# A change to a kernel

A Trainium2 kernel in Tile for eight cores. Each change is traced through the code before it is run; then its result is given, and at the end why.

## The inputs

From the reference program:

~~~python
D_MODEL = 2048
BATCH = 1
SEQ = 256
DEPTH = 1
D_CONV = D_MODEL // 2
CONV_WIDTH = 3
N_HEADS = 16
N_KV_HEADS = 4
HEAD_DIM = 64
D_ATTN = N_HEADS * HEAD_DIM
D_KV = N_KV_HEADS * HEAD_DIM
WINDOW = 128
BLOCK = 128
ROPE_THETA = 10000.0
N_BRANCH = 2
D_FF = 5632
EPS = 1e-6
SPLIT_SIZES = (D_CONV, D_CONV, D_CONV, D_ATTN, D_KV, D_KV, D_MODEL, D_MODEL)
SPLIT_POINTS = tuple(int(p) for p in np.cumsum(SPLIT_SIZES)[:-1])
D_IN_PROJ = int(sum(SPLIT_SIZES))
kernel_name = "hybrid_gated_shortconv_swa_convffn"
_drawn_inputs = setup_float32
def setup_float32(seed: int = 0) -> dict:
    key = jax.random.key(0)
    ks = jax.random.split(key, 16)
    f32 = jnp.float32
    def nrm(k, shape, fan_in):
        return jax.random.normal(k, shape, f32) * (fan_in ** -0.5)
    x = jax.random.normal(ks[0], (BATCH, SEQ, D_MODEL), f32)
    return {
        "x": x,
        "norm_mix_g": 1.0 + 0.02 * jax.random.normal(ks[1], (DEPTH, D_MODEL), f32),
        "w_in": nrm(ks[2], (DEPTH, D_MODEL, D_IN_PROJ), D_MODEL),
        "b_gate": 0.02 * jax.random.normal(ks[3], (DEPTH, N_BRANCH * D_MODEL), f32),
        "conv_a_w": nrm(ks[4], (DEPTH, CONV_WIDTH, D_CONV), CONV_WIDTH),
        "w_out_a": nrm(ks[5], (DEPTH, D_CONV, D_MODEL), D_CONV),
        "sink_logits": 0.5 * jax.random.normal(ks[6], (DEPTH, N_HEADS), f32),
        "w_o_attn": nrm(ks[7], (DEPTH, D_ATTN, D_MODEL), D_ATTN),
        "w_mix_out": nrm(ks[8], (DEPTH, D_MODEL, D_MODEL), D_MODEL),
        "norm_ffn_g": 1.0 + 0.02 * jax.random.normal(ks[9], (DEPTH, D_MODEL), f32),
        "ffn_w_up": nrm(ks[10], (DEPTH, D_MODEL, 2 * D_FF), D_MODEL),
        "ffn_conv_w": nrm(ks[11], (DEPTH, CONV_WIDTH, 2 * D_FF), CONV_WIDTH),
        "ffn_conv_b": 0.02 * jax.random.normal(ks[12], (DEPTH, 2 * D_FF), f32),
        "ffn_w_down": nrm(ks[13], (DEPTH, D_FF, D_MODEL), D_FF),
        "norm_final_g": 1.0 + 0.02 * jax.random.normal(ks[14], (D_MODEL,), f32),
    }
def setup_float32(seed=0):
    import zlib
    import numpy as np
    out = dict(_drawn_inputs(seed))
    spreads = {}
    factors = {'norm_mix_g': 2.88,
     'b_gate': 8.0,
     'sink_logits': 64.0,
     'norm_ffn_g': 12.908,
     'ffn_conv_b': 13.439,
     'norm_final_g': 7.759}
    for name, (base, spread) in spreads.items():
        noise = np.random.default_rng([zlib.crc32(name.encode()), seed]).standard_normal(out[name].shape)
        drawn = base * np.exp(spread * noise) if base else spread * noise
        out[name] = __import__('jax').numpy.asarray(drawn.astype(out[name].dtype))
    for name, factor in factors.items():
        out[name] = (out[name] * factor).astype(out[name].dtype)
    return out
def setup_inputs():
    return {k: jnp.asarray(v).astype(jnp.bfloat16) for k, v in setup_float32(0).items()}
~~~

## The kernel

This version passes the check below. Parts that the changes do not touch are left out, as marked.

~~~python
import numpy as np
import ml_dtypes
from concourse import mybir, bass
from concourse.libnrt import get_dma_mask_from_physical, logical_to_physical_core_id, PhysicalAddress
F32 = mybir.dt.float32
BF = mybir.dt.bfloat16
OP = mybir.AluOpType
AF = mybir.ActivationFunctionType
AX = mybir.AxisListType
RG = [list(range(8))]
P = 128
T = 256
EPS = 1e-6
FF = 5632
FC = 704
def input_shard_spec():
    c = ("core_a", "core_b", "hbm")
    return {
        "w_out_a": (None, None, c),
        "w_o_attn": (None, None, c),
        "w_mix_out": (None, None, c),
        "ffn_w_down": (None, None, c),
        "norm_ffn_g": (None, c),
        "norm_final_g": (c,),
        "conv_a_w": (None, None, c),
        "sink_logits": (None, c),
    }
def _consts():
    ident = np.eye(P, dtype=np.float32)
# ... lines 30 to 44 left out
def kernel(tc, ins, outs):
    nc = tc.nc
    PE, DVE, ACT, POOL, SP = nc.tensor, nc.vector, nc.scalar, nc.gpsimd, nc.sync
    out = outs[0][0]
    x = ins["x"][0].rearrange("(h p) d -> p h d", p=P)
    win = ins["w_in"][0].rearrange("(k p) n -> p k n", p=P)
# ... lines 51 to 58 left out
    def sync_dep(a, b):
        tc.add_manual_dep(
            a.ins, b.ins.name,
            mybir.DependencyInfo(mybir.DependencyClass.Sync, mybir.DependencyReason.DATA),
            reason="pace",
        )
# ... lines 65 to 71 left out
    ):
        z_1 = rp.tile([P, 2, T], BF, name="z_1")
        z_2 = rp.tile([P, 2, T], BF, name="z_2")
        kv = rp.tile([P, T], BF, name="kv")
        r_conv = rp.tile([P, 8, T], BF, name="r_conv")
        r_att = rp.tile([P, 8, T], BF, name="r_att")
        r_m = [rp.tile([P, 8, T], BF, name=f"r_m{j}") for j in range(2)]
        r_h = [rp.tile([P, 8, T], BF, name=f"r_h{j}") for j in range(2)]
        r_ss = rp.tile([P, 8, 2], F32, name="r_ss")
        r_act = [rp.tile([P, 8, T], BF, name=f"r_act{i}") for i in range(5)]
        r_a5 = rp.tile([64, 8, T], BF, name="r_a5")
        r_f = [rp.tile([P, 8, T], BF, name=f"r_f{i}") for i in range(2)]
        r_fs = [rp.tile([P, 8, 1], F32, name=f"r_fs{i}") for i in range(2)]
# ... lines 85 to 88 left out
        ):
            sem_i = iter(cc.sems)
            def bcast(dst, src):
                s = next(sem_i)
                inc = cc.remote_dma_broadcast_einops(dst[:], src, remote_sem=s, repeat="R p f -> S p R f")
                cc.wait_inc(s, inc, acquire=[dst[:]])
            def pair_swap(dst_of, src_own, src_peer):
                s = next(sem_i)
                for arm in tc.SwitchCoreId([mybir.EngineType.Pool], n=256):
                    r = arm.logical % 8
                    me = arm.pa.phys
                    other = logical_to_physical_core_id(arm.logical - r + (r ^ 1), arm.node_id_4, trn_type="TRN2")
                    mask = get_dma_mask_from_physical(me, other)
                    tr = []
                    for who, half, src in ((other, 0x00ff, src_peer(r % 2)), (me, 0xff00, src_own(r % 2))):
                        pa_ = PhysicalAddress.from_phys(who)
                        tr.append(bass.RemoteDMATransfer(
                            dma_engine_mask=mask & half, src=src,
                            dsts=[bass.Dst(dst_of(r % 2), rid=pa_.rid, pnc=pa_.pnc, write_sem=s.sem)],
                        ))
                    cc.remote_dma_fused(tr)
                return s
            xt = sp.tile([P, 2, 2048], BF, name="xt", tag="xt")
            ident = sp.tile([P, P], BF, name="ident")
            prow_g = sp.tile([16, P], BF, name="prow_g")
            prow = sp.tile([9, P], BF, name="prow")
            dum = sp.tile([P, 512], BF, name="dum", tag="hhi")
            DVE.memset(dum[:], 0.0)
            def warm(n):
                ps = pm.tile([P, 512], F32, name="warm_ps", tag="m")
                for _ in range(n):
                    PE.matmul(ps[:], dum[:, 0:P], dum[:], start=True, stop=True)
            warm(6)
            def xload(c):
                ACT.dma_start(out=xt[:, :, 512 * c:512 * c + 512], in_=x[:, :, 512 * c:512 * c + 512])
            xload(0)
            ACT.dma_start(out=ident[:], in_=ident_d[:])
            for c in range(1, 4):
                xload(c)
            POOL.dma_start(out=prow_g[:], in_=ins["norm_mix_g"][0].rearrange("(k p) -> k p", p=P))
            mhalf = sp.tile([P, 2], F32, name="mhalf")
            POOL.memset(mhalf[:], -0.5)
            cvp = sp.tile([P, T + 2], F32, name="cvp")
            POOL.memset(cvp[:], 0.0)
            spid = SP.partition_id()
            w_1 = wp.tile([P, 16, T], BF, name="w_1", tag="w_1")
            off1 = (spid // 2) * 256 + (spid % 2) * 2048 + 1024
            wdmas = []
            for c in range(4):
                wdmas.append(SP.dma_start(out=w_1[:, 4 * c:4 * c + 4], in_=win[:, 4 * c:4 * c + 4, bass.ds(off1, 256)]))
            def wload(dst, src, after=None):
                d = SP.dma_start(out=dst, in_=src)
                sync_dep(d, wdmas[-2])
                if after is not None:
                    sync_dep(d, after)
                wdmas.append(d)
                return d
            w_kv = wp.tile([P, 16, 64], BF, name="w_kv", tag="w_kv")
            wload(w_kv[:], win[:, :, bass.ds((spid // 2) * 64 + (spid % 2) * 256 + 4096, 64)])
            w_2 = wp.tile([P, 16, T], BF, name="w_2", tag="w_2")
            off2 = (spid // 2) * 256 - (spid % 2) * 2048 + 2048
            cst = sp.tile([P, 1152], BF, name="cst")
            for c in range(2):
                wload(w_2[:, 8 * c:8 * c + 8], win[:, 8 * c:8 * c + 8, bass.ds(off2, 256)])
                if c == 0:
                    SP.dma_start(out=cst[:], in_=const_d[:])
            snk = sp.tile([P, 2], BF, name="snk")
            SP.dma_start(out=snk[:], in_=ins["sink_logits"][0].partition_broadcast(P))
            SP.dma_start(out=prow[0:2, :], in_=ins["norm_ffn_g"][0].rearrange("(k p) -> k p", p=P))
            SP.dma_start(out=prow[6:9, :], in_=ins["conv_a_w"][0])
            for a in range(2):
                SP.dma_start(
                    out=prow[2 + 2 * a:4 + 2 * a, :],
                    in_=ins["b_gate"][0, bass.ds(spid * 256 + 2048 * a, 256)].rearrange("(k p) -> k p", p=P),
                )
            rot = cst[:, 0:128]
# ... lines 165 to 167 left out
            xo = sp.tile([P, 2, T], BF, name="xo", tag="xo")
            w_g = [wp.tile([P, 16, T], BF, name=f"w_g{a}", tag=f"w_g{a}") for a in range(2)]
            def gload(a, kh, after=None):
                wload(w_g[a][:, 8 * kh:8 * kh + 8], win[:, 8 * kh:8 * kh + 8, bass.ds(spid * 256 + 4608 + 2048 * a, 256)], after)
            w_oa = wp.tile([P, 8, T], BF, name="w_oa", tag="w_oa")
            w_ob = wp.tile([P, 8, T], BF, name="w_ob", tag="w_ob")
            w_mx = wp.tile([P, 16, T], BF, name="w_mx")
            w_u = wp.tile([P, 2, 16, FC], BF, name="w_u")
            gfb = sp.tile([P, T], BF, name="gfb")
            def uload(a, kh, lo, hi, after=None):
                wload(
                    w_u[:, a, 8 * kh:8 * kh + 8, lo:hi],
                    wup[:, 8 * kh:8 * kh + 8, bass.ds(spid * FC + FF * a + lo, hi - lo)], after,
                )
            ss = sp.tile([P, 2, 4], F32, name="ss")
            xT = sp.tile([P, 16, T], BF, name="xT", tag="xT")
            prm = sp.tile([P, 25], F32, name="prm")
            prmg_ps = pm.tile([P, 16], BF, name="prmg_ps", tag="m")
            acc1 = [pa.tile([P, 512], F32, name="acc", tag="acc")[:, 0:T] for _ in range(2)]
            for c in range(4):
                tps = pm.tile([P, 4, T], BF, name="tps", tag="m")
# ... lines 189 to 198 left out
                for h in range(2):
                    junk = tp.tile([P, 512], BF, name="junk", tag="t")
                    ACT.activation(out=junk[:], in_=xt[:, h, 512 * c:512 * c + 512], func=AF.Square, accum_out=ss[:, h, c:c + 1])
                if c > 0:
                    for j in range(2):
                        for k in range(4 * c - 4, 4 * c):
                            PE.matmul(acc1[j], w_1[:, k, j * P:(j + 1) * P], xT[:, k, :], start=(k == 0), stop=False)
            for j in range(2):
                for k in range(12, 16):
                    PE.matmul(acc1[j], w_1[:, k, j * P:(j + 1) * P], xT[:, k, :], start=False, stop=(k == 15))
            s_1 = sp.tile([P, 2, T], BF, name="s_1", tag="hlo")
            for j in range(2):
                cp1 = ACT.copy(out=s_1[:, j, :], in_=acc1[j])
            gload(0, 0, cp1)
            sem_1 = pair_swap(lambda p_: z_1[:, p_], lambda p_: s_1[:, p_], lambda p_: s_1[:, 1 - p_])
            def rstd_from(ss_ap, nm):
                s2 = sp.tile([P, 2], F32, name=nm + "_s")
                DVE.tensor_reduce(out=s2[:], in_=ss_ap, axis=AX.X, op=OP.add)
                s3 = sp.tile([P, 2], F32, name=nm + "_t")
                DVE.tensor_scalar(out=s3[:], in0=s2[:], scalar1=1.0 / 2048, scalar2=EPS, op0=OP.mult, op1=OP.add)
                r = sp.tile([P, 2], F32, name=nm)
                POOL.tensor_tensor(out=r[:], in0=s3[:], in1=mhalf[:], op=OP.pow)
                return r
            identf = sp.tile([P, P], F32, name="identf")
            DVE.tensor_copy(out=identf[:], in_=ident[:])
            def bc_rows(r, nm):
                ps = pm.tile([P, T], F32, name=nm + "_ps", tag="m")
                for h in range(2):
                    PE.matmul(ps[:, h * P:(h + 1) * P], r[:, h:h + 1].to_broadcast([P, P]), identf[:], start=True, stop=True)
                return ps
            rstd = rstd_from(ss[:], "rstd1")
            def proj(w, lo=0, m=P):
                ps = pa.tile([P, 512], F32, name="acc", tag="acc")[:, 0:T]
                for k in range(16):
                    PE.matmul(ps[0:m, :], w[:, k, lo:lo + m], xT[:, k, :], start=(k == 0), stop=(k == 15))
                return ps
            kv_ps = proj(w_kv, 0, 64)
            s_kv = sp.tile([64, T], BF, name="s_kv")
            cpk = ACT.copy(out=s_kv[:], in_=kv_ps[0:64])
            gload(0, 1, cpk)
            wload(w_oa[:], woa)
            sem_kv = pair_swap(lambda p_: kv[64 * p_:64 * p_ + 64], lambda p_: s_kv[:], lambda p_: s_kv[:])
            acc2 = [pa.tile([P, 512], F32, name="acc", tag="acc")[:, 0:T] for _ in range(2)]
            def unit2(j, klo, khi):
                for k in range(klo, khi):
                    PE.matmul(acc2[j], w_2[:, k, j * P:(j + 1) * P], xT[:, k, :], start=(k == 0), stop=(k == 15))
            s_2 = sp.tile([P, 2, T], BF, name="s_2")
            unit2(0, 0, 16)
            rb_ps = bc_rows(rstd, "rb")
            rb = sp.tile([P, T], F32, name="rb", tag="rb")
            DVE.tensor_copy(out=rb[:], in_=rb_ps[:])
            cosr = sp.tile([P, T], F32, name="cosr", tag="cosr")
            sinr = sp.tile([P, T], F32, name="sinr", tag="sinr")
            DVE.tensor_tensor(out=cosr[:], in0=cosT, in1=rb[:], op=OP.mult)
            DVE.tensor_tensor(out=sinr[:], in0=sinT, in1=rb[:], op=OP.mult)
            rb2 = sp.tile([P, T], F32, name="rb2", tag="rb2")
            ACT.activation(out=rb2[:], in_=rb_ps[:], func=AF.Square)
            ACT.copy(out=s_2[:, 0, :], in_=acc2[0])
            cc.wait_inc(sem_1, 16, acquire=[z_1[:]])
            c_z = z_1[:, 0]
            q_z = z_1[:, 1]
            rq_ps = pm.tile([P, T], F32, name="rq_ps", tag="m")
            PE.matmul(rq_ps[:], rot, q_z, start=True, stop=True)
            q1 = tp.tile([P, T], F32, name="q1", tag="t")
            DVE.tensor_tensor(out=q1[:], in0=q_z, in1=cosr[:], op=OP.mult)
            q2 = tp.tile([P, T], F32, name="q2", tag="t")
            DVE.tensor_tensor(out=q2[:], in0=rq_ps[:], in1=sinr[:], op=OP.mult)
            qr = sp.tile([P, T], BF, name="qr")
            DVE.tensor_tensor(out=qr[:], in0=q1[:], in1=q2[:], op=OP.add)
            cs = tp.tile([P, T], F32, name="cs", tag="t")
# ... lines 269 to 271 left out
            rk_ps = pm.tile([64, T], F32, name="rk_ps", tag="m")
            PE.matmul(rk_ps[:], rot[0:64, 0:64], kv[0:64, :], start=True, stop=True)
            vt_ps = pm.tile([P, 2, P], BF, name="vt_ps", tag="m")
# ... lines 275 to 277 left out
            k1 = tp.tile([64, T], F32, name="k1", tag="t")
            DVE.tensor_tensor(out=k1[:], in0=kv[0:64, :], in1=cosr[0:64, :], op=OP.mult)
            k2 = tp.tile([64, T], F32, name="k2", tag="t")
            DVE.tensor_tensor(out=k2[:], in0=rk_ps[:], in1=sinr[0:64, :], op=OP.mult)
            kr = sp.tile([P, T], BF, name="kr")
# ... lines 283 to 289 left out
            V = sp.tile([P, 2, 64], BF, name="V")
# ... lines 291 to 293 left out
            def gate_mm(a, j):
                return proj(w_g[a], j * P)
            th = [[None, None], [None, None]]
            def gate_act(a, j, ps):
                gt = tp.tile([P, T], F32, name="gt", tag="t")
                DVE.tensor_tensor(out=gt[:], in0=ps[:], in1=rb[:], op=OP.mult)
                t = sp.tile([P, T], F32, name=f"th{a}{j}", tag=("rb2", "cosr", "sinr", "th3")[2 * a + j])
                ACT.activation(out=t[:], in_=gt[:], func=AF.Tanh, bias=gb5[:, 2 * a + j:2 * a + j + 1], scale=0.5)
                th[a][j] = t
            sinkf = sp.tile([P, 2], F32, name="sinkf")
            DVE.tensor_copy(out=sinkf[:], in_=snk[:])
            prm_ps = pm.tile([P, 9], BF, name="prm_ps", tag="m")
            PE.transpose(prm_ps[:], prow[:], ident[0:9, 0:9])
            DVE.tensor_copy(out=prm[:, 16:25], in_=prm_ps[:])
            gb5 = sp.tile([P, 4], F32, name="gb5")
            DVE.tensor_scalar(out=gb5[:], in0=prm[:, 18:22], scalar1=0.5, scalar2=None, op0=OP.mult)
            pr = sp.tile([P, 2, 2, T], BF, name="pr", tag="pr")
            prn = sp.tile([P, 2, 2, T], BF, name="prn", tag="prn")
            ptb = sp.tile([P, 2, 2, T], BF, name="ptb", tag="ptb")
            mx = sp.tile([P, 2, 2], F32, name="mx")
            mm_ = sp.tile([P, 2, 2], F32, name="mm_")
            nm = sp.tile([P, 2, 2], F32, name="nm")
            rs = sp.tile([P, 2, 2], F32, name="rs")
            es = sp.tile([P, 2, 2], F32, name="es")
            den = sp.tile([P, 2, 2], F32, name="den")
            rd = sp.tile([P, 2, 2], F32, name="rd")
            s_ps = []
            for h in range(2):
                s = pm.tile([P, 2, T], F32, name="s_ps", tag="m")
                for b in range(2):
                    PE.matmul(s[:, b, :], ident[:], mask[:, b * T:(b + 1) * T], start=True, stop=False)
                    PE.matmul(s[:, b, :], qr[64 * h:64 * h + 64, b * P:(b + 1) * P], kr[64 * h:64 * h + 64, :], start=False, stop=True)
                s_ps.append(s)
            for h in range(2):
                DVE.tensor_reduce(out=mx[:, h, :], in_=s_ps[h][:], axis=AX.X, op=OP.max)
                DVE.tensor_scalar(out=mm_[:, h, :], in0=mx[:, h, :], scalar1=0.125, scalar2=sinkf[:, h:h + 1], op0=OP.mult, op1=OP.max)
                DVE.tensor_scalar(out=nm[:, h, :], in0=mm_[:, h, :], scalar1=-1.0, scalar2=None, op0=OP.mult)
                for b in range(2):
                    ACT.activation(out=pr[:, h, b, :], in_=s_ps[h][:, b, :], func=AF.Exp, bias=nm[:, h, b:b + 1], scale=0.125, accum_out=rs[:, h, b:b + 1])
                ACT.activation(out=es[:, h, :], in_=nm[:, h, :], func=AF.Exp, bias=sinkf[:, h:h + 1])
            g00 = gate_mm(0, 0)
            g01 = gate_mm(0, 1)
            cc.wait_inc(sem_2, 16, acquire=[z_2[:]])
            DVE.tensor_tensor(out=cvp[:, 1:T + 1], in0=z_2[:, 0], in1=cs[:], op=OP.mult)
            ct = [tp.tile([P, T], F32, name=f"ct{i}", tag="t") for i in range(3)]
            DVE.tensor_scalar(out=ct[0][:], in0=cvp[:, 1:T + 1], scalar1=prm[:, 23:24], scalar2=None, op0=OP.mult)
            def norm_p(h):
                DVE.tensor_tensor(out=den[:, h, :], in0=rs[:, h, :], in1=es[:, h, :], op=OP.add)
                DVE.reciprocal(out=rd[:, h, :], in_=den[:, h, :])
                for b in range(2):
                    DVE.tensor_scalar(out=prn[:, h, b, :], in0=pr[:, h, b, :], scalar1=rd[:, h, b:b + 1], scalar2=None, op0=OP.mult)
# ... lines 345 to 348 left out
            ctr = tp.tile([P, T], F32, name="ctr", tag="t")
            DVE.tensor_tensor(out=ctr[:], in0=ct[2][:], in1=rb[:], op=OP.mult)
            s_conv = sp.tile([P, T], BF, name="s_conv")
# ... lines 352 to 354 left out
            for h in range(2):
                pt_ps = pm.tile([P, 2, T], BF, name="pt_ps", tag="m")
# ... lines 357 to 363 left out
            o_ps = pm.tile([P, T], F32, name="o_ps", tag="m")
# ... lines 365 to 367 left out
            s_att = sp.tile([P, T], BF, name="s_att")
            sa_i = ACT.copy(out=s_att[:], in_=o_ps[:])
            wload(w_mx[:, 8:16], wmx[:, 8:16], sa_i)
            uload(0, 0, 0, 256)
            uload(0, 1, 0, 256)
            bcast(r_att, s_att[:])
            gate_act(1, 0, g10)
            g11 = gate_mm(1, 1)
            ppid = POOL.partition_id()
            prow2 = sp.tile([44, P], BF, name="prow2")
            fw = ins["ffn_conv_w"][0]
            fb = ins["ffn_conv_b"][0]
            for v in range(4):
                src = fw[v] if v < 3 else fb
                for a in range(2):
                    POOL.dma_start(
                        out=prow2[v * 11 + 5 * a:v * 11 + 5 * a + 5, :],
                        in_=src[bass.ds(ppid * FC + FF * a, 640)].rearrange("(k p) -> k p", p=P),
                    )
                    POOL.dma_start(
                        out=prow2[v * 11 + 10:v * 11 + 11, 64 * a:64 * a + 64],
                        in_=src[bass.ds(ppid * FC + FF * a + 640, 64)].unsqueeze(0),
                    )
            xo_ps = pm.tile([P, 2, T], BF, name="xo_ps", tag="m")
            for j in range(2):
                for h in range(2):
                    PE.transpose(xo_ps[:, j, h * P:(h + 1) * P], xo[:, h, j * P:(j + 1) * P], ident[:])
            xT_o = sp.tile([P, 2, T], F32, name="xT_o", tag="pr")
            xg_o = sp.tile([P, 2, T], F32, name="xg_o", tag="prn")
            ACT.copy(out=xT_o[:], in_=xo_ps[:])
            for j in range(2):
                ACT.mul(out=xg_o[:, j, :], in_=xo_ps[:, j, :], mul=prm[:, 16 + j:17 + j])
            g2h = sp.tile([P, 2], F32, name="g2h")
            DVE.tensor_scalar(out=g2h[:], in0=prm[:, 16:18], scalar1=0.5, scalar2=None, op0=OP.mult)
            gate_act(1, 1, g11)
            ident2 = sp.tile([P, 2, T], BF, name="ident2")
            POOL.memset(ident2[:], 0.0)
            for j in range(2):
                POOL.tensor_scalar(out=ident2[:, j, j * P:(j + 1) * P], in0=ident[:], scalar1=2.0, scalar2=None, op0=OP.mult)
            def kacc(ps, w, rv, lo, first, last, ks):
                for n, (kw, kr_) in enumerate(ks):
                    PE.matmul(ps[:], w[:, kw, lo:lo + P], rv[:, kr_, :], start=(first and n == 0), stop=(last and n == len(ks) - 1))
            k8 = [(k, k) for k in range(8)]
            yas = []
            for j in range(2):
                ya = pa.tile([P, 512], F32, name="acc", tag="acc")[:, 0:T]
# ... lines 414 to 416 left out
            for j in range(2):
                ma = tp.tile([P, T], F32, name="ma", tag="t")
                DVE.scalar_tensor_tensor(out=ma[:], in0=th[0][j][:], scalar=1.0, in1=yas[j], op0=OP.add, op1=OP.mult)
                mas.append(ma)
            for j in range(2):
                ma = mas[j]
                yb = pa.tile([P, 512], F32, name="acc", tag="acc")[:, 0:T]
                kacc(yb, w_ob, r_att, j * P, True, True, k8)
                mb = tp.tile([P, T], F32, name="mb", tag="t")
                DVE.scalar_tensor_tensor(out=mb[:], in0=th[1][j][:], scalar=1.0, in1=yb[:], op0=OP.add, op1=OP.mult)
                s_m = sp.tile([P, T], BF, name=f"s_m{j}")
# ... lines 428 to 433 left out
            mxp = [pa.tile([P, 512], F32, name="acc", tag="acc")[:, 0:T] for _ in range(2)]
            for j in range(2):
                kacc(mxp[j], w_mx, r_m[0], j * P, True, False, kp[0])
            hh = sp.tile([P, 2, T], F32, name="hh", tag="ptb")
            for j in range(2):
                kacc(mxp[j], w_mx, r_m[1], j * P, False, True, kp[1])
                s_h = sp.tile([P, T], BF, name=f"s_h{j}")
# ... lines 441 to 443 left out
            hsq = sp.tile([P, 2, T], BF, name="hsq", tag="xo")
            ACT.activation(out=hsq[:], in_=hh[:], func=AF.Square)
            hhi = sp.tile([P, 2, T], BF, name="hhi", tag="hhi")
            hlo = sp.tile([P, 2, T], BF, name="hlo", tag="hlo")
            DVE.tensor_copy(out=hhi[:], in_=hh[:])
            DVE.tensor_tensor(out=hlo[:], in0=hh[:], in1=hhi[:], op=OP.subtract)
            ones = sp.tile([P, 1], BF, name="ones")
            POOL.memset(ones[:], 1.0)
            def up_w(i, a):
                return w_u[:, a, :, P * i:P * i + P] if i < 5 else w_c[:, :, :]
            def up_part(ps, i, a, j):
                w = up_w(i, a)
                for s in range(8):
                    PE.matmul(ps[:], w[:, 2 * s + j, :], r_h[j][:, s, :], start=(j == 0 and s == 0), stop=(j == 1 and s == 7))
            rb3 = sp.tile([P, T], F32, name="rb3", tag="rb")
            Ubuf = sp.tile([P, 4, T + 2], F32, name="Ubuf", tag="xt")
            POOL.memset(Ubuf[:], 0.0)
            un = [0]
            def scale_in(ps):
                U = Ubuf[:, un[0] % 4]
                un[0] += 1
                DVE.tensor_tensor(out=U[:, 1:T + 1], in0=ps[:], in1=rb3[:], op=OP.mult)
                return U
            def tap1(U, row):
                c1 = tp.tile([P, T], F32, name="c1", tag="t")
                ACT.activation(out=c1[:], in_=U[:, 1:T + 1], func=AF.Identity, bias=prm2[:, 33 + row:34 + row], scale=prm2[:, 11 + row:12 + row])
                return c1
            def tap0(U, c1, row):
                c2 = tp.tile([P, T], F32, name="c2", tag="t")
                DVE.scalar_tensor_tensor(out=c2[:], in0=U[:, 0:T], scalar=prm2[:, row:row + 1], in1=c1[:], op0=OP.mult, op1=OP.add)
                return c2
            def tap2(U, c2, row, lo=0, hi=P, dst=None):
                if dst is None:
                    dst = tp.tile([P, T], F32, name="c3", tag="t")[:]
                DVE.scalar_tensor_tensor(out=dst, in0=U[lo:hi, 2:T + 2], scalar=prm2[lo:hi, 22 + row:23 + row], in1=c2[lo:hi, :], op0=OP.mult, op1=OP.add)
                return dst
            def tanh_half(ca, m):
                tt = tp.tile([P, T], F32, name="tt", tag="t")
                ACT.activation(out=tt[0:m], in_=ca, func=AF.Tanh, scale=0.5)
                return tt
            def glu(tt, ca, cg, dst, m):
                sg = tp.tile([P, T], F32, name="sg", tag="t")
                DVE.scalar_tensor_tensor(out=sg[0:m], in0=tt[0:m], scalar=1.0, in1=ca, op0=OP.add, op1=OP.mult)
                DVE.tensor_tensor(out=dst, in0=sg[0:m], in1=cg, op=OP.mult)
            def a_out(i, ps):
                U = scale_in(ps)
                ca = tap2(U, tap0(U, tap1(U, i), i), i)
                tt = tanh_half(ca, P)
                sg = sp.tile([P, T], F32, name=f"sg{i}", tag=("rb2", "cosr", "sinr", "th3")[i % 4])
                DVE.scalar_tensor_tensor(out=sg[:], in0=tt[:], scalar=1.0, in1=ca, op0=OP.add, op1=OP.mult)
                return sg
            def g_out(i, sg, ps):
                U = scale_in(ps)
                cg = tap2(U, tap0(U, tap1(U, 5 + i), 5 + i), 5 + i)
                s_a = sp.tile([P, T], BF, name=f"s_a{i}", tag=f"s_a{i % 3}")
                DVE.tensor_tensor(out=s_a[:], in0=sg[:], in1=cg, op=OP.mult)
                bcast(r_act[i], s_a[:])
            ups = [pa.tile([P, 512], F32, name="acc", tag="acc")[:, 0:T] for _ in range(4)]
            order4 = ((0, 0), (1, 0), (0, 1), (1, 1))
            for n, (i, a) in enumerate(order4):
                up_part(ups[n], i, a, 0)
                if n == 0:
                    s2_ps = pm.tile([P, 2], F32, name="s2_ps", tag="m")
# ... lines 507 to 509 left out
                    s_ss = sp.tile([P, 2], F32, name="s_ss")
                    ss_i = ACT.copy(out=s_ss[:], in_=s2_ps[:])
                    uload(0, 0, 256, 704, ss_i)
                    uload(0, 1, 256, 704)
                    uload(1, 0, 256, 704)
                    uload(1, 1, 256, 704)
                    bcast(r_ss, s_ss[:])
            prm2_ps = pm.tile([P, 44], BF, name="prm2_ps", tag="m")
            PE.transpose(prm2_ps[:], prow2[:], ident[0:44, 0:44])
            prm2 = sp.tile([P, 44], F32, name="prm2")
            ACT.copy(out=prm2[:], in_=prm2_ps[:])
            rstd2 = rstd_from(r_ss[:].rearrange("p r t -> p t r"), "rstd2")
            sgs = {}
            for n, (i, a) in enumerate(order4):
                up_part(ups[n], i, a, 1)
                if n == 0:
                    rb3_ps = bc_rows(rstd2, "rb3")
                    ACT.copy(out=rb3[:], in_=rb3_ps[:])
                if a == 0:
                    sgs[i] = a_out(i, ups[n])
                else:
                    g_out(i, sgs[i], ups[n])
            w_c = wp.tile([P, 16, P], BF, name="w_c", tag="w_g1")
            dps = [pa.tile([P, 512], F32, name="dps", tag="acc")[:, 0:T] for _ in range(2)]
            for h in range(2):
                for j in range(2):
                    PE.matmul(dps[h][:], hhi[:, j, h * P:(h + 1) * P], ident2[:, j, :], start=(j == 0), stop=False)
                    PE.matmul(dps[h][:], hlo[:, j, h * P:(h + 1) * P], ident2[:, j, :], start=False, stop=False)
            wd = [wp.tile([P, 2, 8, T], BF, name=f"wd{i}", tag=("w_1", "w_2", "w_g0")[i]) for i in range(3)]
            w_d = [wd[i // 2][:, i % 2] for i in range(5)]
# ... lines 540 to 545 left out
            def up_tile(i, a):
                ps = pa.tile([P, 512], F32, name="acc", tag="acc")[:, 0:T]
                for j in range(2):
                    up_part(ps, i, a, j)
                return ps
            for i in range(2, 5):
                sgs[i] = a_out(i, up_tile(i, 0))
            for a in range(2):
                POOL.tensor_copy(out=w_c[:, :, 64 * a:64 * a + 64], in_=w_u[:, a, :, 640:704])
            g_out(2, sgs[2], up_tile(2, 1))
            ps = up_tile(5, 0)
            U5 = scale_in(ps)
            c25 = tap0(U5, tap1(U5, 10), 10)
            ca5 = tap2(U5, c25, 10, 0, 64, tp.tile([64, T], F32, name="ca5", tag="t")[:])
            tt5 = tanh_half(ca5, 64)
            cg5 = tap2(U5, c25, 10, 64, 128, tp.tile([64, T], F32, name="cg5", tag="t")[:])
            s_a5 = sp.tile([64, T], BF, name="s_a5")
            glu(tt5, ca5, cg5, s_a5[:], 64)
            bcast(r_a5, s_a5[:])
            a5 = sp.tile([P, 4, T], BF, name="a5", tag="xT")
            r5v = r_a5[:].rearrange("p (b a) n -> p a b n", a=2)
            POOL.tensor_copy(out=a5[0:64], in_=r5v[:, 0])
            POOL.tensor_copy(out=a5[64:128], in_=r5v[:, 1])
            for i in range(3, 5):
                g_out(i, sgs[i], up_tile(i, 1))
            def down(h, i):
                for s in range(4 if i == 5 else 8):
                    if i == 5:
                        l, r = a5[:, s, h * P:(h + 1) * P], w_d5[:, s, :]
                    else:
                        l, r = r_act[i][:, s, h * P:(h + 1) * P], w_d[i][:, s, :]
                    PE.matmul(dps[h][:], l, r, start=False, stop=(i == 4 and s == 7))
            for h, i in ((0, 0), (0, 1), (1, 0), (1, 1), (0, 2), (0, 5), (0, 3)):
                down(h, i)
            for h in range(2):
                for i in ((4,) if h == 0 else (2, 5, 3, 4)):
                    down(h, i)
                s_f = sp.tile([P, T], BF, name=f"s_f{h}")
                DVE.scalar_tensor_tensor(out=s_f[:], in0=dps[h][:], scalar=0.5, in1=gfb[:], op0=OP.mult, op1=OP.mult)
                fj = tp.tile([P, T], BF, name="fj", tag="t")
                s_fs = sp.tile([P, 1], F32, name=f"s_fs{h}")
# ... lines 587 to 589 left out
                f1 = sp.tile([P, 1], F32, name=f"f1{h}")
                DVE.tensor_reduce(out=f1[:], in_=r_fs[h][:].rearrange("p r t -> p t r"), axis=AX.X, op=OP.add)
                f2 = sp.tile([P, 1], F32, name=f"f2{h}")
                DVE.tensor_scalar(out=f2[:], in0=f1[:], scalar1=1.0 / 2048, scalar2=EPS, op0=OP.mult, op1=OP.add)
                f3 = sp.tile([P, 1], F32, name=f"f3{h}")
                POOL.tensor_tensor(out=f3[:], in0=f2[:], in1=mhalf[:, 0:1], op=OP.pow)
                o = wp.tile([P, 2048], BF, name=f"o{h}", tag=("w_oa", "w_ob")[h])
# ... lines 597 to 602 left out
~~~

## The check

Each version is built for the chip and then run in the instruction-level simulator with its race detector on. The run must end, and the outputs must be finite and agree with the reference within bounds. A version can fail by a data race, a semaphore race, a deadlock, NaN or inf, wrong values, a read of memory that it has not written, or a refusal by the build. The simulator fills memory that was never written with NaN and refuses most reads of bytes that still belong to an earlier tile. Tile gives a tile its slot at its first write; tiles of one tag take their slots in the order in which the code first writes them, while other ready work may be reordered; a deadlock over slots is found when the kernel is built.

## Change 1, to the kernel above

~~~diff
--- before.py
+++ after.py
@@ -119,23 +119,22 @@
                 for _ in range(n):
                     PE.matmul(ps[:], dum[:, 0:P], dum[:], start=True, stop=True)
             warm(6)
-            def xload(c):
-                ACT.dma_start(out=xt[:, :, 512 * c:512 * c + 512], in_=x[:, :, 512 * c:512 * c + 512])
-            xload(0)
+            ACT.dma_start(out=xt[:, :, 0:512], in_=x[:, :, 0:512])
             ACT.dma_start(out=ident[:], in_=ident_d[:])
-            for c in range(1, 4):
-                xload(c)
-            POOL.dma_start(out=prow_g[:], in_=ins["norm_mix_g"][0].rearrange("(k p) -> k p", p=P))
+            ACT.dma_start(out=xt[:, :, 512:1024], in_=x[:, :, 512:1024])
             mhalf = sp.tile([P, 2], F32, name="mhalf")
             POOL.memset(mhalf[:], -0.5)
             cvp = sp.tile([P, T + 2], F32, name="cvp")
             POOL.memset(cvp[:], 0.0)
+            SP.dma_start(out=prow_g[:], in_=ins["norm_mix_g"][0].rearrange("(k p) -> k p", p=P))
             spid = SP.partition_id()
             w_1 = wp.tile([P, 16, T], BF, name="w_1", tag="w_1")
             off1 = (spid // 2) * 256 + (spid % 2) * 2048 + 1024
             wdmas = []
-            for c in range(4):
-                wdmas.append(SP.dma_start(out=w_1[:, 4 * c:4 * c + 4], in_=win[:, 4 * c:4 * c + 4, bass.ds(off1, 256)]))
+            for lo, hi in ((0, 4), (4, 8), (8, 16)):
+                if lo == 8:
+                    SP.dma_start(out=xt[:, :, 1024:2048], in_=x[:, :, 1024:2048])
+                wdmas.append(SP.dma_start(out=w_1[:, lo:hi], in_=win[:, lo:hi, bass.ds(off1, 256)]))
             def wload(dst, src, after=None):
                 d = SP.dma_start(out=dst, in_=src)
                 sync_dep(d, wdmas[-2])
@@ -161,6 +160,26 @@
                     out=prow[2 + 2 * a:4 + 2 * a, :],
                     in_=ins["b_gate"][0, bass.ds(spid * 256 + 2048 * a, 256)].rearrange("(k p) -> k p", p=P),
                 )
+            prow2 = sp.tile([11, 4, P], BF, name="prow2")
+            fw = ins["ffn_conv_w"][0].rearrange("v (a n) -> v a n", a=2)
+            fb = ins["ffn_conv_b"][0].rearrange("(a n) -> a n", a=2)
+            for a in range(2):
+                SP.dma_start(
+                    out=prow2[5 * a:5 * a + 5, 0:3, :],
+                    in_=fw[:, a, bass.ds(spid * FC, 640)].rearrange("v (k p) -> k v p", p=P),
+                )
+                SP.dma_start(
+                    out=prow2[5 * a:5 * a + 5, 3, :],
+                    in_=fb[a, bass.ds(spid * FC, 640)].rearrange("(k p) -> k p", p=P),
+                )
+            SP.dma_start(
+                out=prow2[10:11, 0:3, :].rearrange("o v (a c) -> o v a c", a=2),
+                in_=fw[:, :, bass.ds(spid * FC + 640, 64)].unsqueeze(0),
+            )
+            SP.dma_start(
+                out=prow2[10:11, 3, :].rearrange("o (a c) -> o a c", a=2),
+                in_=fb[:, bass.ds(spid * FC + 640, 64)].unsqueeze(0),
+            )
             rot = cst[:, 0:128]
             mask = cst[:, 128:640]
             cosT = cst[:, 640:896]
@@ -210,7 +229,6 @@
             for j in range(2):
                 cp1 = ACT.copy(out=s_1[:, j, :], in_=acc1[j])
             gload(0, 0, cp1)
-            sem_1 = pair_swap(lambda p_: z_1[:, p_], lambda p_: s_1[:, p_], lambda p_: s_1[:, 1 - p_])
             def rstd_from(ss_ap, nm):
                 s2 = sp.tile([P, 2], F32, name=nm + "_s")
                 DVE.tensor_reduce(out=s2[:], in_=ss_ap, axis=AX.X, op=OP.add)
@@ -219,32 +237,27 @@
                 r = sp.tile([P, 2], F32, name=nm)
                 POOL.tensor_tensor(out=r[:], in0=s3[:], in1=mhalf[:], op=OP.pow)
                 return r
-            identf = sp.tile([P, P], F32, name="identf")
-            DVE.tensor_copy(out=identf[:], in_=ident[:])
             def bc_rows(r, nm):
                 ps = pm.tile([P, T], F32, name=nm + "_ps", tag="m")
                 for h in range(2):
                     PE.matmul(ps[:, h * P:(h + 1) * P], r[:, h:h + 1].to_broadcast([P, P]), identf[:], start=True, stop=True)
                 return ps
+            identf = sp.tile([P, P], F32, name="identf")
+            DVE.tensor_copy(out=identf[:], in_=ident[:])
             rstd = rstd_from(ss[:], "rstd1")
+            sem_1 = pair_swap(lambda p_: z_1[:, p_], lambda p_: s_1[:, p_], lambda p_: s_1[:, 1 - p_])
             def proj(w, lo=0, m=P):
                 ps = pa.tile([P, 512], F32, name="acc", tag="acc")[:, 0:T]
                 for k in range(16):
                     PE.matmul(ps[0:m, :], w[:, k, lo:lo + m], xT[:, k, :], start=(k == 0), stop=(k == 15))
                 return ps
             kv_ps = proj(w_kv, 0, 64)
+            rb_ps = bc_rows(rstd, "rb")
             s_kv = sp.tile([64, T], BF, name="s_kv")
             cpk = ACT.copy(out=s_kv[:], in_=kv_ps[0:64])
             gload(0, 1, cpk)
             wload(w_oa[:], woa)
             sem_kv = pair_swap(lambda p_: kv[64 * p_:64 * p_ + 64], lambda p_: s_kv[:], lambda p_: s_kv[:])
-            acc2 = [pa.tile([P, 512], F32, name="acc", tag="acc")[:, 0:T] for _ in range(2)]
-            def unit2(j, klo, khi):
-                for k in range(klo, khi):
-                    PE.matmul(acc2[j], w_2[:, k, j * P:(j + 1) * P], xT[:, k, :], start=(k == 0), stop=(k == 15))
-            s_2 = sp.tile([P, 2, T], BF, name="s_2")
-            unit2(0, 0, 16)
-            rb_ps = bc_rows(rstd, "rb")
             rb = sp.tile([P, T], F32, name="rb", tag="rb")
             DVE.tensor_copy(out=rb[:], in_=rb_ps[:])
             cosr = sp.tile([P, T], F32, name="cosr", tag="cosr")
@@ -253,6 +266,12 @@
             DVE.tensor_tensor(out=sinr[:], in0=sinT, in1=rb[:], op=OP.mult)
             rb2 = sp.tile([P, T], F32, name="rb2", tag="rb2")
             ACT.activation(out=rb2[:], in_=rb_ps[:], func=AF.Square)
+            acc2 = [pa.tile([P, 512], F32, name="acc", tag="acc")[:, 0:T] for _ in range(2)]
+            def unit2(j, klo, khi):
+                for k in range(klo, khi):
+                    PE.matmul(acc2[j], w_2[:, k, j * P:(j + 1) * P], xT[:, k, :], start=(k == 0), stop=(k == 15))
+            s_2 = sp.tile([P, 2, T], BF, name="s_2")
+            unit2(0, 0, 16)
             ACT.copy(out=s_2[:, 0, :], in_=acc2[0])
             cc.wait_inc(sem_1, 16, acquire=[z_1[:]])
             c_z = z_1[:, 0]
@@ -302,11 +321,6 @@
                 th[a][j] = t
             sinkf = sp.tile([P, 2], F32, name="sinkf")
             DVE.tensor_copy(out=sinkf[:], in_=snk[:])
-            prm_ps = pm.tile([P, 9], BF, name="prm_ps", tag="m")
-            PE.transpose(prm_ps[:], prow[:], ident[0:9, 0:9])
-            DVE.tensor_copy(out=prm[:, 16:25], in_=prm_ps[:])
-            gb5 = sp.tile([P, 4], F32, name="gb5")
-            DVE.tensor_scalar(out=gb5[:], in0=prm[:, 18:22], scalar1=0.5, scalar2=None, op0=OP.mult)
             pr = sp.tile([P, 2, 2, T], BF, name="pr", tag="pr")
             prn = sp.tile([P, 2, 2, T], BF, name="prn", tag="prn")
             ptb = sp.tile([P, 2, 2, T], BF, name="ptb", tag="ptb")
@@ -331,6 +345,11 @@
                 for b in range(2):
                     ACT.activation(out=pr[:, h, b, :], in_=s_ps[h][:, b, :], func=AF.Exp, bias=nm[:, h, b:b + 1], scale=0.125, accum_out=rs[:, h, b:b + 1])
                 ACT.activation(out=es[:, h, :], in_=nm[:, h, :], func=AF.Exp, bias=sinkf[:, h:h + 1])
+            prm_ps = pm.tile([P, 9], BF, name="prm_ps", tag="m")
+            PE.transpose(prm_ps[:], prow[:], ident[0:9, 0:9])
+            DVE.tensor_copy(out=prm[:, 16:25], in_=prm_ps[:])
+            gb5 = sp.tile([P, 4], F32, name="gb5")
+            DVE.tensor_scalar(out=gb5[:], in0=prm[:, 18:22], scalar1=0.5, scalar2=None, op0=OP.mult)
             g00 = gate_mm(0, 0)
             g01 = gate_mm(0, 1)
             cc.wait_inc(sem_2, 16, acquire=[z_2[:]])
@@ -373,21 +392,6 @@
             bcast(r_att, s_att[:])
             gate_act(1, 0, g10)
             g11 = gate_mm(1, 1)
-            ppid = POOL.partition_id()
-            prow2 = sp.tile([44, P], BF, name="prow2")
-            fw = ins["ffn_conv_w"][0]
-            fb = ins["ffn_conv_b"][0]
-            for v in range(4):
-                src = fw[v] if v < 3 else fb
-                for a in range(2):
-                    POOL.dma_start(
-                        out=prow2[v * 11 + 5 * a:v * 11 + 5 * a + 5, :],
-                        in_=src[bass.ds(ppid * FC + FF * a, 640)].rearrange("(k p) -> k p", p=P),
-                    )
-                    POOL.dma_start(
-                        out=prow2[v * 11 + 10:v * 11 + 11, 64 * a:64 * a + 64],
-                        in_=src[bass.ds(ppid * FC + FF * a + 640, 64)].unsqueeze(0),
-                    )
             xo_ps = pm.tile([P, 2, T], BF, name="xo_ps", tag="m")
             for j in range(2):
                 for h in range(2):
@@ -459,45 +463,66 @@
             Ubuf = sp.tile([P, 4, T + 2], F32, name="Ubuf", tag="xt")
             POOL.memset(Ubuf[:], 0.0)
             un = [0]
-            def scale_in(ps):
+            def s1(i, a, ps):
+                row = 5 * a + i if i < 5 else 10
+                rows = (row, 16 + row, 32 + row, 48 + row)
                 U = Ubuf[:, un[0] % 4]
                 un[0] += 1
                 DVE.tensor_tensor(out=U[:, 1:T + 1], in0=ps[:], in1=rb3[:], op=OP.mult)
-                return U
-            def tap1(U, row):
                 c1 = tp.tile([P, T], F32, name="c1", tag="t")
-                ACT.activation(out=c1[:], in_=U[:, 1:T + 1], func=AF.Identity, bias=prm2[:, 33 + row:34 + row], scale=prm2[:, 11 + row:12 + row])
-                return c1
-            def tap0(U, c1, row):
+                ACT.activation(out=c1[:], in_=U[:, 1:T + 1], func=AF.Identity, bias=prm2[:, rows[3]:rows[3] + 1], scale=prm2[:, rows[1]:rows[1] + 1])
+                return U, c1, rows
+            def tap0(st):
+                U, c1, rows = st
                 c2 = tp.tile([P, T], F32, name="c2", tag="t")
-                DVE.scalar_tensor_tensor(out=c2[:], in0=U[:, 0:T], scalar=prm2[:, row:row + 1], in1=c1[:], op0=OP.mult, op1=OP.add)
+                DVE.scalar_tensor_tensor(out=c2[:], in0=U[:, 0:T], scalar=prm2[:, rows[0]:rows[0] + 1], in1=c1[:], op0=OP.mult, op1=OP.add)
                 return c2
-            def tap2(U, c2, row, lo=0, hi=P, dst=None):
+            def tap2(st, c2, lo=0, hi=P, dst=None):
+                U, c1, rows = st
                 if dst is None:
                     dst = tp.tile([P, T], F32, name="c3", tag="t")[:]
-                DVE.scalar_tensor_tensor(out=dst, in0=U[lo:hi, 2:T + 2], scalar=prm2[lo:hi, 22 + row:23 + row], in1=c2[lo:hi, :], op0=OP.mult, op1=OP.add)
+                DVE.scalar_tensor_tensor(out=dst, in0=U[lo:hi, 2:T + 2], scalar=prm2[lo:hi, rows[2]:rows[2] + 1], in1=c2[lo:hi, :], op0=OP.mult, op1=OP.add)
                 return dst
             def tanh_half(ca, m):
                 tt = tp.tile([P, T], F32, name="tt", tag="t")
                 ACT.activation(out=tt[0:m], in_=ca, func=AF.Tanh, scale=0.5)
                 return tt
-            def glu(tt, ca, cg, dst, m):
-                sg = tp.tile([P, T], F32, name="sg", tag="t")
-                DVE.scalar_tensor_tensor(out=sg[0:m], in0=tt[0:m], scalar=1.0, in1=ca, op0=OP.add, op1=OP.mult)
-                DVE.tensor_tensor(out=dst, in0=sg[0:m], in1=cg, op=OP.mult)
-            def a_out(i, ps):
-                U = scale_in(ps)
-                ca = tap2(U, tap0(U, tap1(U, i), i), i)
-                tt = tanh_half(ca, P)
+            sgs = {}
+            pend = []
+            def s2(i, a, st):
+                c2 = tap0(st)
+                if i == 5:
+                    ca = tap2(st, c2, 0, 64, tp.tile([64, T], F32, name="ca5", tag="t")[:])
+                    cg = tap2(st, c2, 64, 128, tp.tile([64, T], F32, name="cg5", tag="t")[:])
+                    tt = tanh_half(ca, 64)
+                    sg = tp.tile([64, T], F32, name="sg5", tag="t")
+                    DVE.scalar_tensor_tensor(out=sg[:], in0=tt[0:64], scalar=1.0, in1=ca, op0=OP.add, op1=OP.mult)
+                    s_a5 = sp.tile([64, T], BF, name="s_a5")
+                    DVE.tensor_tensor(out=s_a5[:], in0=sg[:], in1=cg, op=OP.mult)
+                    bcast(r_a5, s_a5[:])
+                elif a == 0:
+                    ca = tap2(st, c2)
+                    sgs[i] = (tanh_half(ca, P), ca)
+                else:
+                    cg = tap2(st, c2)
+                    if isinstance(sgs[i], tuple):
+                        s3(i)
+                    s_a = sp.tile([P, T], BF, name=f"s_a{i}", tag=f"s_a{i % 3}")
+                    DVE.tensor_tensor(out=s_a[:], in0=sgs[i][:], in1=cg, op=OP.mult)
+                    bcast(r_act[i], s_a[:])
+            def s3(i):
+                tt, ca = sgs[i]
                 sg = sp.tile([P, T], F32, name=f"sg{i}", tag=("rb2", "cosr", "sinr", "th3")[i % 4])
                 DVE.scalar_tensor_tensor(out=sg[:], in0=tt[:], scalar=1.0, in1=ca, op0=OP.add, op1=OP.mult)
-                return sg
-            def g_out(i, sg, ps):
-                U = scale_in(ps)
-                cg = tap2(U, tap0(U, tap1(U, 5 + i), 5 + i), 5 + i)
-                s_a = sp.tile([P, T], BF, name=f"s_a{i}", tag=f"s_a{i % 3}")
-                DVE.tensor_tensor(out=s_a[:], in0=sg[:], in1=cg, op=OP.mult)
-                bcast(r_act[i], s_a[:])
+                sgs[i] = sg
+            def step(i=None, a=None, ps=None):
+                nxt = [] if i is None else [(i, a, s1(i, a, ps))]
+                for i_ in list(sgs):
+                    if isinstance(sgs[i_], tuple):
+                        s3(i_)
+                for p_ in pend:
+                    s2(*p_)
+                pend[:] = nxt
             ups = [pa.tile([P, 512], F32, name="acc", tag="acc")[:, 0:T] for _ in range(4)]
             order4 = ((0, 0), (1, 0), (0, 1), (1, 1))
             for n, (i, a) in enumerate(order4):
@@ -514,21 +539,21 @@
                     uload(1, 0, 256, 704)
                     uload(1, 1, 256, 704)
                     bcast(r_ss, s_ss[:])
-            prm2_ps = pm.tile([P, 44], BF, name="prm2_ps", tag="m")
-            PE.transpose(prm2_ps[:], prow2[:], ident[0:44, 0:44])
-            prm2 = sp.tile([P, 44], F32, name="prm2")
-            ACT.copy(out=prm2[:], in_=prm2_ps[:])
+            prm2_ps = pm.tile([P, 64], BF, name="prm2_ps", tag="m")
+            for v in range(4):
+                PE.transpose(prm2_ps[:, 16 * v:16 * v + 11], prow2[:, v, :], ident[0:11, 0:11])
+            prm2 = sp.tile([P, 64], F32, name="prm2")
+            ACT.copy(
+                out=prm2[:].rearrange("p (v r) -> p v r", v=4)[:, :, 0:11],
+                in_=prm2_ps[:].rearrange("p (v r) -> p v r", v=4)[:, :, 0:11],
+            )
             rstd2 = rstd_from(r_ss[:].rearrange("p r t -> p t r"), "rstd2")
-            sgs = {}
             for n, (i, a) in enumerate(order4):
                 up_part(ups[n], i, a, 1)
                 if n == 0:
                     rb3_ps = bc_rows(rstd2, "rb3")
                     ACT.copy(out=rb3[:], in_=rb3_ps[:])
-                if a == 0:
-                    sgs[i] = a_out(i, ups[n])
-                else:
-                    g_out(i, sgs[i], ups[n])
+                step(i, a, ups[n])
             w_c = wp.tile([P, 16, P], BF, name="w_c", tag="w_g1")
             dps = [pa.tile([P, 512], F32, name="dps", tag="acc")[:, 0:T] for _ in range(2)]
             for h in range(2):
@@ -549,25 +574,18 @@
                     up_part(ps, i, a, j)
                 return ps
             for i in range(2, 5):
-                sgs[i] = a_out(i, up_tile(i, 0))
+                step(i, 0, up_tile(i, 0))
             for a in range(2):
                 POOL.tensor_copy(out=w_c[:, :, 64 * a:64 * a + 64], in_=w_u[:, a, :, 640:704])
-            g_out(2, sgs[2], up_tile(2, 1))
-            ps = up_tile(5, 0)
-            U5 = scale_in(ps)
-            c25 = tap0(U5, tap1(U5, 10), 10)
-            ca5 = tap2(U5, c25, 10, 0, 64, tp.tile([64, T], F32, name="ca5", tag="t")[:])
-            tt5 = tanh_half(ca5, 64)
-            cg5 = tap2(U5, c25, 10, 64, 128, tp.tile([64, T], F32, name="cg5", tag="t")[:])
-            s_a5 = sp.tile([64, T], BF, name="s_a5")
-            glu(tt5, ca5, cg5, s_a5[:], 64)
-            bcast(r_a5, s_a5[:])
+            step(2, 1, up_tile(2, 1))
+            step(5, 0, up_tile(5, 0))
+            step(3, 1, up_tile(3, 1))
+            step(4, 1, up_tile(4, 1))
+            step()
             a5 = sp.tile([P, 4, T], BF, name="a5", tag="xT")
             r5v = r_a5[:].rearrange("p (b a) n -> p a b n", a=2)
             POOL.tensor_copy(out=a5[0:64], in_=r5v[:, 0])
             POOL.tensor_copy(out=a5[64:128], in_=r5v[:, 1])
-            for i in range(3, 5):
-                g_out(i, sgs[i], up_tile(i, 1))
             def down(h, i):
                 for s in range(4 if i == 5 else 8):
                     if i == 5:
~~~

### Trace

1. Hunks in diff order.
   - Loads: `xt` in three DMAs (two ACT, one SP), `prow_g` on SP, `w_1` in three pieces, so `wdmas` starts with 3 entries.
   - `prow2` becomes `[11, 4, P]`, loaded by six SP DMAs.
   - `sem_1 = pair_swap(...)` moves below `rstd`; `identf` moves below `def bc_rows`.
   - `rb_ps` and its readers move ahead of `unit2(0, 0, 16)` (tags "m", "acc").
   - `prm_ps`, `prm[:, 16:25]` and `gb5` move below the softmax exponentials.
   - The old POOL `prow2` loads and `ppid` go.
   - The conv helpers become `s1`, `s2`, `s3`, `step` (tag "t", `Ubuf`, sg tags).
   - `prm2` becomes `[P, 64]` from four transposes.
   - The tail calls `step`; the `a5` copies follow all steps.

2. Loads. `xt` columns 0:512, 512:1024 and 1024:2048 cover 2048. `w_1` pieces (0,4), (4,8), (8,16) cover 16. The first `wload` takes `wdmas[-2]`, which is piece (4,8); it exists. `prow_g` is 16 rows of 128 from 2048 elements, written before the transposes that need it. No reader loses its writer. The uses of `prow_g` are in lines left out, but name and shape stay.

3. Does `prow2` hold the right numbers?
   - `fw` is 3 x 11264 viewed as `[3, 2, 5632]`. `fw[:, a, bass.ds(spid * FC, 640)]` rearranged is `[5, 3, 128]`, the shape of `prow2[5 * a:5 * a + 5, 0:3, :]`.
   - Element (5a+k, v, p) is tap v at column FF·a + 704·core + 128k + p, the old address.
   - For core 7 the tail ends at 4928 + 640 + 64 = 5632, in bounds.
   - Row 10 has destination `[1, 3, 2, 64]` and the same source shape; its bias has `[1, 2, 64]` on both sides.
   - Rows 0-4, 5-9 and 10, with v 0-2 and 3, are all written. Partition steps sit in dim 0 only, and `spid` is SP's register used on SP. The last dim is contiguous.
   - `ppid` has no remaining printed reader.

4. Are the four transposes legal in one bank?
   - Input `prow2[:, v, :]` is 11 x 128 and output is 128 x 11 bf16 at byte 32v, word aligned. The Trainium skill says a 2-byte PE transpose writes pairs, with zero beside an odd last slot. Eleven elements therefore also zero column 16v+11, a gap column.
   - The next group starts at 16v+16, so nothing needed is overwritten.
   - A 2-byte transpose overwrites and never accumulates, so clearing bits between them costs nothing.
   - `ACT.copy` reads only `[:, :, 0:11]`, all written. The gaps in `prm2` stay unwritten: are they read? `rows = (row, 16 + row, 32 + row, 48 + row)` with row at most 10 never touches columns 11-15 of a group.
   - Row is 5a+i for i below 5, and 10 for i = 5. Tap 0, scale, tap 2 and bias match the former row, 11+row, 22+row, 33+row.

5. Moved swap. `sem_1` is still the first `next(sem_i)`, and `sem_kv` the next, so pairing of semaphores stays. `s_1` is written by `cp1` before it. On POOL the `pow` now comes first; it needs `s3` from DVE, which needs `ss` from ACT. None of these needs a peer, so no cross-core cycle. `bc_rows` closes over `identf`, assigned before its first call.

6. `rb_ps` before `unit2`. The PE matmuls need `rstd` and `identf`, both written above. Its readers are `rb` and `rb2`, right after. `acc2` takes "acc" slots after `kv_ps`, as before, and `kv_ps` is freed by `cpk`. The tag "m" bank is freed without needing `unit2`. No cycle.

7. Moved `prm_ps`. Readers of `prm[:, 16:25]` or `gb5` between old and new places: `mx`, `mm_`, `nm`, `pr`, `es` use `sinkf`, `s_ps`, not `prm`. The first printed use is `prm[:, 23:24]` after the `sem_2` wait, and `gate_act` calls come after `g00`. In tag "m" order `prm_ps` now follows both `s_ps`, whose releases need only DVE and ACT work that does not read `prm`. Closed.

8. The new pipeline by hand.
   - step(0,0): `s1`, pending (0,0).
   - step(1,0): `s1`; `s2(0,0)` leaves `sgs[0]` a tuple.
   - step(0,1): `s3(0)` writes sg0 (rb2); `s2(1,0)`.
   - step(1,1): `s3(1)` (cosr); `s2(0,1)` uses sg0, bcast 0.
   - step(2,0): `s2(1,1)`, bcast 1. step(3,0): `s2(2,0)`.
   - step(4,0): `s3(2)` (sinr), `s2(3,0)`. step(2,1): `s3(3)` (th3), `s2(4,0)`.
   - step(5,0): `s3(4)` takes rb2 again; its last reader was bcast 0's product in step(1,1), earlier. `s2(2,1)`.
   - step(3,1): `s2(5,0)`, bcast a5. step(4,1): bcast 3. step(): bcast 4.
   
   Broadcast order stays 0, 1, 2, a5, 3, 4, so semaphores stay in order. Every pending entry is flushed once. `list(sgs)` makes replacing values safe.

9. `Ubuf` lanes: trip n writes lane n%4 and its last read is in step n+1; the lane is rewritten at n+4. It is one tile, so overlaps are ordered by tracking. Halo columns keep the memset zeros. `ps` is read inside `s1` of its own step, so accumulators are released no later than before, and `dps` finds its slots.

10. Does tag "t" deadlock?
    - At most times c1 of the next unit, ca and tt live together; a further c1 makes 4 before `s3` frees two.
    - The worst trip is `s2(5,0)`: c1(3,1), ca5, cg5, tt, sg5, which is 5 at once (c2 is free after cg5). The old code had 4 there (ca5, tt5, cg5, sg).
    - The pool's `bufs` is in lines left out. With free slots given to whichever tile comes next, 5 suffice. Under fixed rotation the distance from c1(3,1) to c2(3,1) is 7, needing 8, but slots come from a free pool. A count of 4 is the only failing case, and no printed line shows it.

11. `s2` and `s3` as function names against `rstd_from`: its `s2`, `s3` are local there, so no clash. `sg5` reads `tt[0:64]`, written by `tanh_half(ca, 64)`. For cg5 both SBUF tensor inputs start at partition 64, the same quadrant.

12. `a5` copies now follow all steps. `r_a5` is acquired inside `bcast` earlier; `down` with i = 5 comes later. `w_c` is copied by POOL before `up_tile(5, 0)`. `r_act` and `s_a` tags: s_a3 reuses s_a0's slot after bcast 0 was sent, in order.

13. Space, printed tiles in 32-byte units. Weights: 96256. `rp`: 60032. Single `sp` tiles, old: about 47360. Sum 203648; new adds 768 (`prow2`) and 64 (`prm2`), giving 204480. Against about 212,800 (about 208 KiB), about 8,300 remain for tag "t" at 1024 a slot and tiles not shown. Eight slots fit with little over; hidden tiles leave the total unformable. This is a residual doubt, not a finding.

14. Weighing: values, rows, semaphore order, halos and slots of sg trace through. The riskiest new access is the packed `prm2` path, closed by the `[:, :, 0:11]` views and rows up to 10. The remaining risks are the slot count of "t" and SBUF space, both decided by lines left out. A pass is forecast.

Verdict before the run: it passes the check (chance of passing: 83 in 100).

### Result

The version passed the check.

## Why change 1 passed

A near version read memory that it had not written, or went out of bounds:

~~~text
concourse.bass_interp.WorkerFailure: Worker process crashed during simulation: 1 (exit code 1), 2 (exit code 1), 3 (exit code 1), 4 (exit code 1), 5 (exit code 1), 6 (exit code 1), 7 (exit code 1), 8 (exit code 1)
Worker 1 raised ValueError: prow_140: access pattern [[256, 2], [1, 256]] at element offset 256, with 2-byte elements, spans bytes [0, 512) of each partition, counted from the tensor's first byte there, but the tensor's bytes there are [0, 256). On trn2 a run past the end does not wrap into the next partition: it lands on whatever is allocated after the tensor in the same one. Keep the access inside the tensor, or allocate one tensor that covers the whole range
[cut]
~~~

From that version to this one:

~~~diff
--- before.py
+++ after.py
@@ -156,26 +156,27 @@
             SP.dma_start(out=prow[0:2, :], in_=ins["norm_ffn_g"][0].rearrange("(k p) -> k p", p=P))
             SP.dma_start(out=prow[6:9, :], in_=ins["conv_a_w"][0])
-            SP.dma_start(
-                out=prow[2:6, :].rearrange("(a k) p -> a k p", a=2),
-                in_=ins["b_gate"][0].rearrange("(a n) -> a n", a=2)[:, bass.ds(spid * 256, 256)].rearrange("a (k p) -> a k p", p=P),
-            )
-            prow2 = sp.tile([44, P], BF, name="prow2")
-            fw = ins["ffn_conv_w"][0].rearrange("v (a n) -> a v n", a=2)
+            for a in range(2):
+                SP.dma_start(
+                    out=prow[2 + 2 * a:4 + 2 * a, :],
+                    in_=ins["b_gate"][0, bass.ds(spid * 256 + 2048 * a, 256)].rearrange("(k p) -> k p", p=P),
+                )
+            prow2 = sp.tile([11, 4, P], BF, name="prow2")
+            fw = ins["ffn_conv_w"][0].rearrange("v (a n) -> v a n", a=2)
             fb = ins["ffn_conv_b"][0].rearrange("(a n) -> a n", a=2)
             for a in range(2):
                 SP.dma_start(
-                    out=prow2[15 * a:15 * a + 15, :].rearrange("(v k) p -> v k p", v=3),
-                    in_=fw[a, :, bass.ds(spid * FC, 640)].rearrange("v (k p) -> v k p", p=P),
+                    out=prow2[5 * a:5 * a + 5, 0:3, :],
+                    in_=fw[:, a, bass.ds(spid * FC, 640)].rearrange("v (k p) -> k v p", p=P),
+                )
+                SP.dma_start(
+                    out=prow2[5 * a:5 * a + 5, 3, :],
+                    in_=fb[a, bass.ds(spid * FC, 640)].rearrange("(k p) -> k p", p=P),
                 )
             SP.dma_start(
-                out=prow2[30:40, :].rearrange("(a k) p -> a k p", a=2),
-                in_=fb[:, bass.ds(spid * FC, 640)].rearrange("a (k p) -> a k p", p=P),
+                out=prow2[10:11, 0:3, :].rearrange("o v (a c) -> o v a c", a=2),
+                in_=fw[:, :, bass.ds(spid * FC + 640, 64)].unsqueeze(0),
             )
             SP.dma_start(
-                out=prow2[40:43, :].rearrange("v (a c) -> v a c", a=2),
-                in_=fw.rearrange("a v n -> v a n")[:, :, bass.ds(spid * FC + 640, 64)],
-            )
-            SP.dma_start(
-                out=prow2[43:44, :].rearrange("v (a c) -> v a c", a=2),
+                out=prow2[10:11, 3, :].rearrange("o (a c) -> o a c", a=2),
                 in_=fb[:, bass.ds(spid * FC + 640, 64)].unsqueeze(0),
             )
@@ -464,9 +465,6 @@
             un = [0]
             def s1(i, a, ps):
-                if i < 5:
-                    t0, tb = 15 * a + i, 30 + 5 * a + i
-                    rows = (t0, t0 + 5, t0 + 10, tb)
-                else:
-                    rows = (40, 41, 42, 43)
+                row = 5 * a + i if i < 5 else 10
+                rows = (row, 16 + row, 32 + row, 48 + row)
                 U = Ubuf[:, un[0] % 4]
                 un[0] += 1
@@ -542,8 +540,12 @@
                     uload(1, 1, 256, 704)
                     bcast(r_ss, s_ss[:])
-            prm2_ps = pm.tile([P, 44], BF, name="prm2_ps", tag="m")
-            PE.transpose(prm2_ps[:], prow2[:], ident[0:44, 0:44])
-            prm2 = sp.tile([P, 44], F32, name="prm2")
-            ACT.copy(out=prm2[:], in_=prm2_ps[:])
+            prm2_ps = pm.tile([P, 64], BF, name="prm2_ps", tag="m")
+            for v in range(4):
+                PE.transpose(prm2_ps[:, 16 * v:16 * v + 11], prow2[:, v, :], ident[0:11, 0:11])
+            prm2 = sp.tile([P, 64], F32, name="prm2")
+            ACT.copy(
+                out=prm2[:].rearrange("p (v r) -> p v r", v=4)[:, :, 0:11],
+                in_=prm2_ps[:].rearrange("p (v r) -> p v r", v=4)[:, :, 0:11],
+            )
             rstd2 = rstd_from(r_ss[:].rearrange("p r t -> p t r"), "rstd2")
             for n, (i, a) in enumerate(order4):
~~~

The batched load into `prow2` must put several taps of several column blocks into few partitions. `prow2[5 * a:5 * a + 5, 0:3, :]` keeps it right: the block index k is alone on dim 0, one row per step, while tap v and p run inside that row.

The near version split the partition axis instead. Its `prow[2:6, :].rearrange("(a k) p -> a k p", a=2)` leads with a, a step of 256 elements (two rows of 128), and leaves k as a later dim. k and p merge into the `[1, 256]` of the message, 512 bytes in a 256-byte row; offset 256 is row 2. So the message names `prow_140`, the `b_gate` load. The passing version keeps one DMA per a there, with two rows on dim 0.

Two of the near `prow2` views, `"(v k) p -> v k p"` and `"(a k) p -> a k p"`, have the same form; the run shown stopped at `prow`, so whether they would be refused is not shown. The `[11, 4, P]` layout avoids it, and `16 * v` groups with `rows = (row, 16 + row, 32 + row, 48 + row)` read back the same taps.

The message gives the deciding rule, that a run past the row's end stays in its partition; the Trainium skill's DMA rules say the same and add that partitions come from dim 0 alone.

On a chip. No chip run of this version is shown, and a pass in the simulator leaves that open.

The trace in hindsight. The forecast was right. Step 3 decided it: "Partition steps sit in dim 0 only", said there of `prow2`, is what the near version's `b_gate` load broke in `prow`, and steps 4 and 8 close the layout's readers and the new order of work. The recounts hold: 96256, 60032 and 47360 sum to 203648; 768 and 64 more give 204480, leaving about 8,300; the peak of 5 live "t" tiles also stands. Step 10's `bufs` and step 13's hidden tiles rested on left-out lines; the build and run settle both doubts for this version. Step 7's placing of the first `gate_act` calls also leaned on left-out lines, and the pass agrees with it.

To carry over. When several small DMAs into SBUF rows are merged into one, write the destination as [step, count] pairs and check that only dim 0 steps partitions; if a split of the partition axis leaves part of it in a later dim, move that index into the free dimension or keep separate DMAs.
